# Transformer block: gated linear and differential attention, routed experts, gated embedding

A Trainium2 kernel in Tile, and a series of changes to it. Each change is traced through the code, then its result is given.

The kernel runs one block on 256 tokens of width 1024, held as two 128-row token tiles in `xh`. Weights stream from HBM through the `wst` pool and the tagged slots, those of the projections and the embedding gate are split into high and low float32r parts, and they feed matmuls that accumulate in two PSUM pools of four banks each, `psa` and `psb`. Experts run in groups of four; for the last two groups `down` and `scatter` write 256-column pieces of the result, and `turn` transposes each finished piece for the embedding-gate matmuls, which `gate` accumulates in four banks `pg[t, n]`. The tail applies a sigmoid, multiplies by `ple`, adds to `xh`, sums squares into `sso`, takes an inverse root into `ro` and stores the scaled rows. Semaphores follow from the accesses to tiles in the order in which the code issues them, and the `Ordered` wrappers keep an engine's instructions in program order while their `on` flag is set.

## The inputs

The reference program's inputs, by name, type and shape:

~~~text
x: float32 [1, 256, 1024]
p: float32 [1, 1, 256, 256]
positions: int32 [1, 256]
attn_norm: float32 [1, 1024]
w_in: float32 [1, 1024, 5136]
w_a2: float32 [1, 16, 256]
b_a: float32 [1, 256]
gla_norm: float32 [1, 128]
lambda_q1: float32 [1, 64]
lambda_k1: float32 [1, 64]
lambda_q2: float32 [1, 64]
lambda_k2: float32 [1, 64]
diff_subln: float32 [1, 128]
w_branch_a: float32 [1, 512, 1024]
w_branch_b: float32 [1, 512, 1024]
w_out: float32 [1, 1024, 1024]
ffn_norm: float32 [1, 1024]
w_router_group: float32 [1, 1024, 4]
b_router_group: float32 [1, 4]
w_router_expert: float32 [1, 1024, 32]
b_router_expert: float32 [1, 32]
w_gate: float32 [1, 32, 1024, 256]
w_up: float32 [1, 32, 1024, 256]
w_down: float32 [1, 32, 256, 1024]
w_ple: float32 [1, 256, 1024]
ple_norm: float32 [1, 1024]
w_ple_gate: float32 [1, 1024, 1024]
final_norm: float32 [1024]
~~~

## The kernel

This version passes the check below. Parts that the changes do not touch are left out, as marked.

~~~python
from contextlib import ExitStack
import numpy as np
import concourse.bass as bass
import concourse.tile as tile
from concourse import mybir
from concourse.masks import make_identity
from concourse._compat import with_exitstack
F32 = mybir.dt.float32
F32R = mybir.dt.float32r
BF16 = mybir.dt.bfloat16
I32 = mybir.dt.int32
U32 = mybir.dt.uint32
AF = mybir.ActivationFunctionType
ALU = mybir.AluOpType
AX = mybir.AxisListType
PSUM = bass.MemoryType.PSUM
P = 128
T = 256
NT = T // P
D = 1024
KC = D // P
EPS = 1e-6
LAMBDA_INIT = 0.2
NEG = -3.0e38
NE = 32
CAP = 32
NQ = NE // 4
FE = 256
NSLOT = 22
NFREE = NSLOT - 11
EVERY = 3
LATE = 2
WARM = 4, 4, 2, 1, 2, 2, 2
LAG = 7
DUM1, DUM2, DUM3 = 2, 3, 0
C_GQK, C_GV, C_GR, C_AL = 0, 512, 1024, 1536
C_DQ, C_DK, C_DV, C_GA, C_GB = 1552, 2064, 2576, 3088, 4112
class Ordered:
    def __init__(self, tc, engine):
        self.tc, self.engine, self.on = tc, engine, True
    def __getattr__(self, name):
        def call(*args, **kwargs):
            ins = getattr(self.engine, name)(*args, **kwargs)
            return self.tc.keep_in_program_order(ins) if self.on else ins
        return call
# ... lines 46 to 52 left out
):
# ... lines 54 to 57 left out
    cst = ctx.enter_context(tc.tile_pool(name="cst", bufs=1))
    slots = ctx.enter_context(tc.tile_pool(name="slots", bufs=1))
    psa = ctx.enter_context(tc.tile_pool(name="psa", bufs=4, space=PSUM))
    psb = ctx.enter_context(tc.tile_pool(name="psb", bufs=4, space=PSUM))
    stage = ExitStack()
    wst = stage.enter_context(tc.tile_pool(name="wst", bufs=3))
    def slot(k, shape, dtype, name):
        return slots.tile([P] + shape, dtype, tag=f"S{k}", name=name)
    def acc_bank(name):
        return psa.tile([P, 512], F32, tag="pa", name=name)
    def bank(name):
        return psb.tile([P, 512], F32, tag="pb", name=name)
    V, A, E, Y, Q = (Ordered(tc, e) for e in (nc.vector, nc.scalar, nc.tensor, nc.sync, nc.gpsimd))
    def col(t, a):
        return a[:, t:t + 1]
    xh = cst.tile([P, NT, D], F32, name="xh")
# ... lines 74 to 88 left out
    wr = cst.tile([P, KC, 40], F32, name="wr")
    brt = cst.tile([P, 40], F32, name="brt")
    warm = cst.tile([P, 1], F32, name="warm")
# ... lines 92 to 97 left out
    ident = cst.tile([P, P], F32, name="ident")
    make_identity(nc, ident)
    halfpi = cst.tile([P, 1], F32, name="halfpi")
# ... lines 101 to 111 left out
    ind = cst.tile([P, 2], F32, name="ind")
# ... lines 113 to 118 left out
    cmask = cst.tile([P, P], F32, name="cmask")
    Q.memset(cmask, 0.0)
    Q.affine_select(cmask, cmask, pattern=[[-1, P]], compare_op=ALU.is_ge, fill=NEG, base=0, channel_multiplier=1)
    iota = cst.tile([P, NE], F32, name="iota")
    Q.iota(iota, pattern=[[1, NE]], base=0, channel_multiplier=0, allow_small_or_imprecise_dtypes=True)
    def rsqrt_steps(y, ss, scale):
        n = y.shape[-1]
        v = cst.tile([P, 8], F32, tag="rs_v", name="rs_v", bufs=2)[:, 0:n]
        a = cst.tile([P, 8], F32, tag="rs_a", name="rs_a", bufs=2)[:, 0:n]
# ... lines 128 to 132 left out
        for _ in range(3):
# ... lines 134 to 136 left out
            else:
                V.tensor_tensor(a, y, y, ALU.mult)
                V.tensor_tensor(a, a, v, ALU.mult)
            V.scalar_tensor_tensor(y, a, 1.5, y, ALU.add, ALU.mult)
    def rsqrt(ss, n, scale, name):
        y = cst.tile([P, n], F32, tag=f"rs_{name}", name=f"{name}_y")
        for _ in rsqrt_steps(y, ss, scale):
            pass
        return y
# ... lines 146 to 148 left out
    for q in range(NQ):
        tiles += [("gu", q, k) for k in range(KC)] + [("d", q, j) for j in range(4) if q < NQ - LATE]
    for j in range(4):
        tiles += [("dq", NQ - LATE + c, j) for c in range(LATE)] + [("wg", 0, j)]
    wtiles = {}
    order = iter(range(len(tiles)))
    def slot_of(i):
        return ring[i] if i < len(ring) else ring2[(i - len(ring)) % len(ring2)]
    halves = []
    def refill(n=1, whole=True):
        for _ in range(n):
            i = next(order, None)
            if i is None:
                break
            wt = slot(slot_of(i), [4, 512], F32, f"wt{i}")
            flat = wt.rearrange("p a b -> p (a b)").rearrange("p (k n) -> p k n", k=2)
            kind, q, j = tiles[i]
            if kind == "gu":
                wtiles[tiles[i]] = wt
                for c, w in enumerate((w_gate, w_up)):
                    halves.append((wt[:, :, c * FE:(c + 1) * FE], w[4 * q:4 * q + 4, j * P:(j + 1) * P, :].rearrange("e p f -> p e f")))
            elif kind == "dq":
                dst = wt.rearrange("p a b -> p (a b)").rearrange("p (e n) -> p e n", e=8)
                wtiles[tiles[i]] = dst
                src = w_down[4 * q:4 * q + 4, :, j * 256:(j + 1) * 256].rearrange("e (k p) n -> p (e k) n", p=P)
                halves.extend((dst[:, 4 * e:4 * e + 4, :], src[:, 4 * e:4 * e + 4, :]) for e in range(2))
            else:
                wtiles[tiles[i]] = flat
                src = (w_down[4 * q + j] if kind == "d" else w_ple_gate[j * 256:(j + 1) * 256, :]).rearrange("(k p) n -> p k n", p=P)
                halves.extend([(flat, src)] if whole and kind == "d" else [(flat[:, k, :], src[:, k, :]) for k in range(2)])
        while whole and halves:
            Y.dma_start(*halves.pop(0))
    def split(hi, lo, src, gain):
        if gain is None:
            return (A.activation(hi, src, AF.Copy),
                    V.tensor_tensor(lo, src, hi.bitcast(F32), ALU.subtract))
        return (A.activation(hi, src, AF.Copy, scale=gain),
                V.scalar_tensor_tensor(lo, src, gain, hi.bitcast(F32), ALU.mult, ALU.subtract))
    xT = [slot(i, [KC, T], F32R, f"xT{i}") for i in range(2)]
    sinT = cst.tile([P, NT, 8], F32, name="sinT")
    cosT = cst.tile([P, NT, 8], F32, name="cosT")
    def wait(n):
        for _ in range(n):
            yield 1
    def small_loads():
        yield from wait(6)
        for dst, src in ((wa2, w_a2), (babc, b_a.to_broadcast([P, 256])), (vecs[0:8, :], ffn_norm[0].rearrange("(k p) -> k p", p=P)), (vecs[8:9, :], gla_norm), (vecs[9:10, :], diff_subln),
                         *((lams[:, j, :], l.to_broadcast([P, 64])) for j, l in enumerate((lambda_q1, lambda_k1, lambda_q2, lambda_k2)))):
            yield 1
            Y.dma_start(dst, src)
    def rope_steps():
# ... lines 200 to 207 left out
        MAGIC = 12582912.0
        Q.tensor_scalar(rnd, ang, float(np.float32(1.0 / (2 * np.pi))), MAGIC, ALU.mult, ALU.add)
        Q.tensor_scalar(rnd, rnd, MAGIC, None, ALU.subtract)
        c1 = 201.0 / 32.0
        c2 = 253.0 / 131072.0
        c3 = float(np.float32(2 * np.pi - c1 - c2))
        for c in (c1, c2, c3):
            Q.tensor_scalar(tmpa, rnd, -c, None, ALU.mult)
            Q.tensor_tensor(ang, ang, tmpa, ALU.add)
        Q.tensor_scalar(ang, ang, 3.1415925, -3.1415925, ALU.min, ALU.max)
        yield from wait(4)
# ... lines 219 to 226 left out
    def x_transposed():
        for q in range(2):
            for t in range(NT):
                xps[q, t] = bank(f"pxT{t}{q}")
                for j in range(4):
                    E.transpose(xps[q, t][:, j * P:(j + 1) * P], xh[:, t, (4 * q + j) * P:(4 * q + j + 1) * P], ident)
    def x_parts(k):
        q, j = k // 4, k % 4
        for t in range(NT):
            split(xT[0][:, k, t * P:(t + 1) * P], xT[1][:, k, t * P:(t + 1) * P], xps[q, t][:, j * P:(j + 1) * P], g_attn[:, k:k + 1])
    scr = cst.tile([P, P], BF16, name="scr")
    ssx = cst.tile([P, NT], F32, name="ssx")
    rstd = []
    ready = []
    def until(what):
        while what not in ready:
            yield 1
    def x_norm():
        yield from wait(4)
        for t in range(NT):
            yield 1
            A.activation(xsq, xh[:, t, :], AF.Square, accum_out=ssx[:, t:t + 1])
        rstd.append(cst.tile([P, NT], F32, name="rstd"))
        yield 1
        yield from rsqrt_steps(rstd[0], ssx, 1.0 / D)
        yield 1
        for t in range(NT):
            A.activation(gqk[t], gqk_acc[t], AF.Copy, scale=col(t, rstd[0]))
        ready.append("rstd")
    units, raws, parts, fill = [], {}, {}, list(range(NFREE))
    back, side = lanes = [[], []]
    def raw_load(i):
        if i < len(units) and i not in raws and i not in parts and i >= state["i"]:
            src, kc, n, name = units[i][0]
            raws[i] = wst.tile([P, kc, n], F32, tag="w_raw", name=f"{name}_r", bufs=4)
            Y.dma_start(raws[i], src.rearrange("(k p) n -> p k n", p=P))
    def part(i):
        if i < len(units) and i not in parts:
            src, kc, n, name = units[i][0]
            if i < KC:
                x_parts(i)
            parts[i] = [wst.tile([P, kc, n], F32R, tag=f"w_{c}", name=f"{name}_{c}") for c in "hl"]
            split(parts[i][0], parts[i][1], raws.pop(i), None)
    def step(n=1, lane=0):
        for _ in range(n):
            gens = lanes[lane]
            while gens:
                try:
                    waits[lane] = next(gens[0]) or 2
                    break
                except StopIteration:
                    gens.pop(0)
    def both(*gens):
        gens = list(gens)
        while gens:
            for g in list(gens):
                try:
                    next(g)
                except StopIteration:
                    gens.remove(g)
            yield 1
    def run(upto):
        while state["i"] < upto:
# ... lines 290 to 300 left out
            for lane in range(2):
                waits[lane] -= 1
                if waits[lane] <= 0:
                    waits[lane] = 2
                    step(lane=lane)
            if i >= KC and i % EVERY == EVERY - 1:
                if fill and not halves:
                    fill.pop()
                    refill(whole=False)
# ... lines 310 to 313 left out
    def mm3(acc, a, b, first, last):
        E.matmul(acc, a[0], b[0], start=first, stop=False)
        E.matmul(acc, a[1], b[0], start=False, stop=False)
        E.matmul(acc, a[0], b[1], start=False, stop=last)
    def stream(aT, nk, w, c0, name, done, mk=acc_bank):
        acc = []
        def emit(k):
            def f(ws):
                if k == 0:
                    acc.extend(mk(f"{name}_{t}") for t in range(NT))
                for t in range(NT):
                    mm3(acc[t], [a[:, k, t * P:(t + 1) * P] for a in aT], [w_[:, 0, :] for w_ in ws], k == 0, k == nk - 1)
            return f
        for k in range(nk):
            units.append(((w[k * P:(k + 1) * P, c0:c0 + 512], 1, 512, f"{name}_{k}"), emit(k),
                          (lambda: done(acc)) if k == nk - 1 else None))
    def proj(c0, dst, name, then=None):
        def done(acc):
            for t in range(NT):
                A.activation(dst[t], acc[t], AF.Copy, scale=col(t, rstd[0]))
            if then is not None:
                back.append(then())
        stream(xT, KC, w_in, c0, name, done)
    gq = slot(2, [4, 512], F32, "gq")
# ... lines 338 to 348 left out
    gains = cst.tile([P, 10], F32, name="gains")
    g_ffn, g_gla = gains[:, 0:8], gains[:, 8:9]
    g_diff = cst.tile([P, 1], F32, name="g_diff")
    nlam = cst.tile([P, 1], F32, name="nlam")
    def small_steps():
        pv = bank("pv2")
        E.transpose(pv[:, 0:10], vecs, ident[0:10, 0:10])
        V.tensor_copy(gains, pv[:, 0:10])
        V.tensor_scalar(g_diff, gains[:, 9:10], 1.0 - LAMBDA_INIT, None, ALU.mult)
        V.tensor_tensor(lams[:, 0::2, :], lams[:, 0::2, :], lams[:, 1::2, :], ALU.mult)
        V.tensor_reduce(lsum, lams[:, 0::2, :], AX.X, ALU.add)
        yield 1
        A.activation(lsum, lsum, AF.Exp)
        V.tensor_tensor(nlam, lsum[:, 1:2], lsum[:, 0:1], ALU.subtract)
        V.tensor_scalar(nlam, nlam, LAMBDA_INIT, None, ALU.subtract)
        yield 1
    back.append(both(rope_steps(), x_norm(), small_loads()))
    back.append(small_steps())
    pal = []
    def forget(k0):
        def f(ws):
            if k0 == 0:
                pal.append(acc_bank("pal"))
            for k in range(k0, k0 + 4):
                mm3(pal[0][:, 0:T], [w[:, k - k0, :] for w in ws], [a[:, k, :] for a in xT], k == 0, k == KC - 1)
            if k0:
                V.tensor_copy(alT, pal[0][0:16, 0:T])
        return f
    def log_gate():
        yield from until("rstd")
        for t in range(NT):
            pl = bank(f"pl{t}")
            E.matmul(pl[:, 0:256], alT[:, t * P:(t + 1) * P], wa2, start=True, stop=True)
            V.scalar_tensor_tensor(xl[:, t, :], pl[:, 0:256], col(t, rstd[0]), babc, ALU.mult, ALU.add)
        A.activation(la, xl, AF.Abs)
        A.activation(la, la, AF.Exp, scale=-1.0)
        yield 2
        A.activation(la, la, AF.Ln, bias=1.0)
        yield 3
        V.scalar_tensor_tensor(la, xl, 0.0, la, ALU.min, ALU.subtract)
        ready.append("la")
    for k0 in range(0, KC, 4):
        units.append(((w_in[k0 * P:(k0 + 4) * P, C_AL:C_AL + P], 4, P, f"w_al{k0}"), forget(k0),
                      (lambda: side.append(log_gate())) if k0 else None))
    gla = slot(3, [2048], F32, "gla")
    sts = gla[:, 0:1536].rearrange("p (i h j v) -> p i h j v", i=3, h=2, j=2)
    qd = gla[:, 1536:2048].rearrange("p (i n) -> p i n", i=2)
    glb = slot(4, [4, 4, P], F32, "glb")
    osl = slot(6, [4, 4, P], F32, "osl")
    oa, ob = [osl[:, t] for t in range(NT)], [osl[:, 2 + t] for t in range(NT)]
    decT = cst.tile([P, 2, 2 * NT], F32, name="decT")
    states = [None]
    Q.memset(gla[:, 0:1536], 0.0)
    Q.memset(glb[:, 0:2], 0.0)
    attT, qdT = [glb[:, t] for t in range(NT)], []
    ssa = cst.tile([P, NT, 4], F32, name="ssa")
    def gla_steps():
        yield from until("la")
        for t in range(NT):
            pb = bank(f"pb{t}")
            E.matmul(pb[:, 0:256], tri, la[:, t, :], start=True, stop=True)
            E.matmul(pb[:, 256:512], tru, la[:, t, :], start=True, stop=True)
            pd = bank(f"pd{t}")
            for hp in range(2):
                E.matmul(pd[:, 2 * hp:2 * hp + 2], la[:, t, hp * P:(hp + 1) * P], ind, start=True, stop=True)
            A.activation(decT[:, :, 2 * t:2 * t + 2], pd[:, 0:4].rearrange("p (h c) -> p h c", h=2), AF.Exp)
            A.activation(eb[:, 0, :], pb[:, 0:256], AF.Exp)
            A.activation(eb[:, 1, :], pb[:, 0:256], AF.Exp, scale=-1.0)
            A.activation(eb[:, 2, :], pb[:, 256:512], AF.Exp)
            V.scalar_tensor_tensor(qd[:, 0, :], gqk[t][:, 0:256], 0.125, eb[:, 0, :], ALU.mult, ALU.mult)
            V.tensor_tensor(qd[:, 1, :], gqk[t][:, 256:512], eb[:, 1, :], ALU.mult)
            Q.tensor_tensor(ke, gqk[t][:, 256:512], eb[:, 2, :], ALU.mult)
            yield
            pq = bank(f"pq{t}")
            for i in range(2):
                for hp in range(2):
                    E.transpose(pq[:, (2 * i + hp) * P:(2 * i + hp + 1) * P], qd[:, i, hp * P:(hp + 1) * P], ident)
            qkT = glb[:, 2 + t].rearrange("p (a b) c -> p a b c", a=2)
            V.tensor_copy(glb[:, 2 + t], pq.rearrange("p (a c) -> p a c", a=4))
            qdT.append(qkT)
            yield
            for j in range(2):
# ... lines 431 to 435 left out
            yield 1
            for c in range(2 if t < NT - 1 else 1):
                rc = slice(64 * c, 64 * c + 64)
                pu = bank(f"pu{t}{c}")
# ... lines 440 to 443 left out
                for j in range(2):
                    r = slice(64 * j, 64 * j + 64)
                    for hp in range(2):
                        src = pu[r, hp * P:(hp + 1) * P]
                        if states[-1] is None:
                            V.tensor_copy(st[r, hp, j, :], src)
                        else:
                            V.scalar_tensor_tensor(st[r, hp, j, :], states[-1][r, hp, j, :],
                                                           decT[r, hp, 2 * t + c:2 * t + c + 1], src, ALU.mult, ALU.add)
                states.append(st)
            yield
        for t in range(NT):
            po = bank(f"po{t}")
            cs = [c for c in range(2) if states[2 * t + c] is not None]
            def intra(h, c=None):
                r = slice(0, P) if c is None else slice(64 * c, 64 * c + 64)
                E.matmul(po[r, h * P:(h + 1) * P], attT[t][:, h, r], gv[t][:, h * P:(h + 1) * P], start=h == 0,
                                 stop=h == 3 and c not in cs)
            for h in range(3):
                intra(h)
# ... lines 464 to 469 left out
            for h in range(4):
                A.activation(scr, po[:, h * P:(h + 1) * P], AF.Square, accum_out=ssa[:, t, h:h + 1])
            V.tensor_copy(oa[t].rearrange("p h v -> p (h v)"), po)
            yield 1
        fill.append(0)
    proj(C_GV, gv, "gv", gla_steps)
    dqk_s = slot(7, [NT, 2, 8, 64], F32, "dqk")
# ... lines 477 to 479 left out
    ssb = cst.tile([P, NT, 4], F32, name="ssb")
    def rotate():
        for t in range(NT):
# ... lines 483 to 491 left out
            Q.tensor_tensor(x1, rt[0], rt[1], ALU.subtract)
            Q.tensor_tensor(x2, rt[2], rt[3], ALU.add)
        return diff_steps()
    def diff_steps():
# ... lines 496 to 507 left out
        mx = cst.tile([P, NT, 8], F32, name="mx")
        sm = cst.tile([P, NT, 8], F32, name="sm")
        def scores(t):
            nk, s = t + 1, ss[t]
            per = 512 // (nk * P)
            for g in range(8 // per):
# ... lines 514 to 519 left out
                pv3 = pp.rearrange("p (j k) -> p j k", j=per)
                sl = s[:, g * per:(g + 1) * per, :]
                if nk > 1:
                    A.activation(sl[:, :, 0:(nk - 1) * P], pv3[:, :, 0:(nk - 1) * P], AF.Copy)
                V.tensor_tensor(sl[:, :, (nk - 1) * P:], pv3[:, :, (nk - 1) * P:], cmask.unsqueeze(1).to_broadcast([P, per, P]), ALU.add)
                V.tensor_reduce(mx[:, t, g * per:(g + 1) * per], sl, AX.X, ALU.max)
                V.tensor_scalar(mx[:, t, g * per:(g + 1) * per], mx[:, t, g * per:(g + 1) * per], -0.125, None, ALU.mult)
                yield 1
        def exps(t):
            for hc in range(8):
                A.activation(ss[t][:, hc, :], ss[t][:, hc, :], AF.Exp, scale=0.125, bias=mx[:, t, hc:hc + 1], accum_out=sm[:, t, hc:hc + 1])
                if hc % 2:
                    yield 1
        def weights(t):
            s = ss[t]
            V.reciprocal(sm[:, t], sm[:, t])
            V.tensor_scalar(sm[:, t, 4:8], sm[:, t, 4:8], nlam, None, ALU.mult)
            for h in range(4):
                V.tensor_scalar(s[:, 4 + h, :], s[:, 4 + h, :], sm[:, t, 4 + h:5 + h], None, ALU.mult)
                V.scalar_tensor_tensor(s[:, h, :], s[:, h, :], sm[:, t, h:h + 1], s[:, 4 + h, :], ALU.mult, ALU.add)
                yield 1
        def outputs(t):
# ... lines 542 to 555 left out
            for h in range(4):
                A.activation(scr, po[:, h * P:(h + 1) * P], AF.Square, accum_out=ssb[:, t, h:h + 1])
                if h == 1:
                    yield 1
            fill.append(0)
            yield 1
        yield from scores(0)
# ... lines 563 to 573 left out
    def gate_r(acc):
        for t in range(NT):
            A.activation(sr[t], acc[t], AF.Copy, scale=col(t, rstd[0]))
        back.append(head_steps(1))
    def gate_ab(b, n):
        def done(acc):
            if b == n == 0:
                sgr.append(slot(7, [NT, 512], F32, "sgr"))
                A.activation(sgr[0], dvs[:, 2:4, :], AF.Sigmoid)
                side.append(head_steps(0))
            for t in range(NT):
                A.activation(sg[t][:, b, n * 512:(n + 1) * 512], acc[t], AF.Sigmoid, scale=col(t, rstd[0]))
        return done
    oTs, sgr = {}, []
    def head_steps(b):
        o, ss = ((oa, ssa), (ob, ssb))[b]
        r = cst.tile([P, 4 * NT], F32, name=f"ro{b}")
# ... lines 591 to 601 left out
        for t in range(NT):
            pt = bank(f"poT{t}{b}")
            for h in range(4):
                E.transpose(pt[:, h * P:(h + 1) * P], o[t][:, h, :], ident)
            sl = [oT[:, i, :, t * P:(t + 1) * P] for i in range(2)]
            split(sl[0], sl[1], pt.rearrange("p (h t) -> p h t", h=4), (g_gla, g_diff)[b])
            yield 2 - b
    stream(xT, KC, w_in, C_GR, "gr", gate_r)
# ... lines 610 to 626 left out
    def branch(b, n):
        def done(acc):
            for t in range(NT):
                sl = sg[t][:, b, n * 512:(n + 1) * 512]
                V.tensor_tensor(sl, acc[t], sl, ALU.mult)
            if b == 1:
                back.append(merge_steps(n))
        return done
    def merge_steps(n):
        if n == 0:
            mT.extend(slot(i, [KC, T], F32R, f"mT{i}") for i in range(2))
        for t in range(NT):
            sl = sg[t][:, 0, n * 512:(n + 1) * 512]
            V.tensor_tensor(sl, sl, sg[t][:, 1, n * 512:(n + 1) * 512], ALU.add)
        yield 3
# ... lines 642 to 655 left out
    def out_unit(k, n):
        def f(ws):
            if k == 0 and n == 0:
                accw.extend([acc_bank(f"wo{m}_{t}") for m in range(2)] for t in range(NT))
            if k == KC - 1 and n == 0:
                accw.append(ws)
                return
            ms = [(n, ws)] if k < KC - 1 else [(0, accw.pop()), (1, ws)]
            for t in range(NT):
                for m, w in ms:
                    mm3(accw[t][m], [a[:, k, t * P:(t + 1) * P] for a in mT], [w_[:, 0, :] for w_ in w], k == 0, k == KC - 1)
        return f
# ... lines 668 to 674 left out
    ss2 = cst.tile([P, NT, 2], F32, name="ss2")
    ph1 = {}
    def h1_half(t, n):
        sl = xh[:, t, n * 512:(n + 1) * 512]
        V.tensor_tensor(sl, accw[t][n], sl, ALU.add)
        ph1[t, n] = bank(f"ph1T{t}{n}")
        for j in range(4):
            k = 4 * n + j
            E.transpose(ph1[t, n][:, j * P:(j + 1) * P], xh[:, t, k * P:(k + 1) * P], ident)
    def h1_square(t, n):
        A.activation(accw[t][n], xh[:, t, n * 512:(n + 1) * 512], AF.Square, scale=1.0 / 32, accum_out=ss2[:, t, n:n + 1])
# ... lines 686 to 694 left out
    wk = ctx.enter_context(tc.tile_pool(name="wk", bufs=1))
    scr = wk.tile([P, D], BF16, name="scr2")
    def xg_tile(name):
        return wk.tile([P, KC, P], F32, tag="xg", name=name)
    def ys_tile(name):
        return wk.tile([P, D], F32, tag="ys", name=name)
    onesb = wk.tile([P, P], BF16, name="onesb")
    Q.memset(onesb, 1.0)
    trib = wk.tile([P, P], BF16, name="trib")
    Q.affine_select(trib, onesb, pattern=[[1, P]], compare_op=ALU.is_ge, fill=0.0, base=0, channel_multiplier=-1)
    def transposed(dst, t, name):
        for q in range(2):
            pt = bank(f"{name}{t}{q}")
            for j in range(4):
                k = 4 * q + j
                E.transpose(pt[:, j * P:(j + 1) * P], xh[:, t, k * P:(k + 1) * P], ident)
            V.tensor_tensor(dst[:, 4 * q:4 * q + 4, :], pt.rearrange("p (k t) -> p k t", k=4),
                                    g_ffn[:, 4 * q:4 * q + 4].unsqueeze(2).to_broadcast([P, 4, P]), ALU.mult)
    lg = wk.tile([P, NT, 40], F32, name="lg")
    Mb = wk.tile([P, NT, NE], BF16, name="Mb")
    comb = wk.tile([P, NT, NE], F32, name="comb")
    rk = wk.tile([P, NT, NE], F32, name="rk")
    h1T = [xg_tile("h1T0"), ys_tile("h1T1").rearrange("p (k s) -> p k s", k=KC)]
    prs = [acc_bank(f"pr{t}") for t in range(NT)]
    rstd2 = wk.tile([P, NT], F32, name="rstd2")
    mhalf = wk.tile([P, 1], F32, name="mhalf")
    Q.memset(mhalf, -0.5)
    def inv_root(y, ms):
        V.scalar_tensor_tensor(y, ms[:, 0:1], EPS, ms[:, 1:2], ALU.add, ALU.add)
        Q.tensor_tensor(y, y, mhalf, ALU.pow)
# ... lines 725 to 734 left out
    def sm(shape, name, dt=F32):
        return wk.tile([P] + shape, dt, name=f"r_{name}")
# ... lines 737 to 741 left out
    def one_hot(q, t):
        if q not in dfs:
            dfs[q] = wk.tile([P, NT, 4, CAP], F32, tag="df", name=f"df{q}")
            pqs[q] = wk.tile([P, NT, 4 * CAP], F32, tag="pq", name=f"pq{q}")
        df = dfs[q][:, t]
        yield V.tensor_tensor(df, rk[:, t, 4 * q:4 * q + 4].unsqueeze(2).to_broadcast([P, 4, CAP]),
                              iota[:, 0:CAP].unsqueeze(1).to_broadcast([P, 4, CAP]), ALU.subtract)
        yield V.tensor_scalar(pqs[q][:, t, :], df.rearrange("p e s -> p (e s)"), 1.0, col(t, rstd2), ALU.is_equal, ALU.mult)
    def gather(q, t):
        if q not in pgs:
            pgs[q] = [bank(f"pxg{q}{kk}") for kk in range(2)]
        for kk in range(2):
            for j in range(4):
                k = 4 * kk + j
                E.matmul(pgs[q][kk][:, j * P:(j + 1) * P], xh[:, t, k * P:(k + 1) * P], pqs[q][:, t, :],
                         start=t == 0 and j == 0, stop=t == NT - 1 and j == 3)
                yield 1
# ... lines 759 to 781 left out
    def keep_warm(n):
        idle = bank("idle") if n else None
        for _ in range(n):
            E.matmul(idle[:, 0:P], ident, ident, start=True, stop=True)
# ... lines 786 to 793 left out
    def late():
# ... lines 795 to 804 left out
        V.tensor_tensor(oh, oh, pe.unsqueeze(3).to_broadcast([P, NT, 2, NE]), ALU.mult)
        V.tensor_tensor(comb, oh[:, :, 0, :], oh[:, :, 1, :], ALU.add)
    def counts():
        pc = bank("pc")
        for t in range(NT):
            E.matmul(pc[:, 0:NE], onesb, Mb[:, t, :], start=t == 0, stop=t == NT - 1)
        cmax = wk.tile([P, 1], F32, name="cmax")
        over = wk.tile([P, 1], I32, name="over")
        V.tensor_reduce(cmax, pc[:, 0:NE], AX.X, ALU.max)
        V.tensor_scalar(over, cmax, CAP + 0.5, None, ALU.is_gt)
        return over
    def overflow():
        flag = nc.values_load(counts()[0:1, 0:1], min_val=0, max_val=1)
        with tc.If(flag > 0):
            cw = wk.tile([P, NT, NE], F32, name="ov_cw")
# ... lines 820 to 823 left out
            pb4 = [bank(f"ov_p{i}") for i in range(4)]
            wt2 = scr.bitcast(F32)
            hT = wk.tile([P, 4, P], F32, tag="hT", name="ov_hT").rearrange("p (f t) s -> p f (t s)", f=2)
            hh = wk.tile([P, FE], F32, tag="hs", name="ov_h")
# ... lines 828 to 849 left out
    def ple_steps():
# ... lines 851 to 859 left out
        one = wk.tile([64, P], F32, name="one")
# ... lines 861 to 874 left out
        sse = wk.tile([P, NT, 2], F32, name="sse")
        for t in range(NT):
            for n in range(2):
                pe = bank(f"ple{t}{n}")
                for k in range(2):
                    E.matmul(pe, pT[:, k, t * P:(t + 1) * P], wpl[:, k, n * 512:(n + 1) * 512], start=k == 0, stop=k == 1)
                A.activation(scr[:, 0:512], pe, AF.Square, accum_out=sse[:, t, n:n + 1])
                V.tensor_copy(ple[:, t, n * 512:(n + 1) * 512], pe)
            yield
        V.tensor_tensor(sse[:, :, 0:1], sse[:, :, 0:1], sse[:, :, 1:2], ALU.add)
        rse = rsqrt(sse[:, :, 0:1].rearrange("p t o -> p (t o)"), NT, 1.0 / D, "re")
        for t in range(NT):
# ... lines 887 to 891 left out
    def experts_in(q):
        pw = wk.tile([P, NT, 4, CAP], F32, tag="pw", name=f"pw{q}")
# ... lines 894 to 910 left out
        for k in range(KC):
            wt = wtiles.pop(("gu", q, k))
            for j in range(4):
                E.matmul(ph[32 * j:32 * j + 32, :], xg[:, k, 32 * j:32 * j + 32], wt[:, j, :],
                                 start=k == 0, stop=k == KC - 1)
            if not (q == 1 and 3 <= k <= 6):
                refill()
            elif k == 6:
                next(own)
            if q == NQ - 1 and k >= 5:
                E.on = True
                keep_warm(WARM[k - 5])
        hs = wk.tile([P, 256], F32, tag="hs", name=f"hs{q}")
        if q == NQ - 1:
            A.on = True
        late_one = q >= NQ - LATE
        pt = bank(f"phT{q}")
        if late_one:
# ... lines 929 to 939 left out
        if late_one:
            V.scalar_tensor_tensor(hs, hs, wsl[q], ph[:, 256:512], ALU.mult, ALU.mult)
        else:
            V.tensor_tensor(hs, hs, ph[:, 256:512], ALU.mult)
            for t in range(NT):
# ... lines 945 to 951 left out
        else:
            hTs[q] = wk.tile([P, 4, P], F32, tag="hT", name=f"hT{q}")
            V.tensor_copy(hTs[q].rearrange("p a b -> p (a b)"), pt)
    for q in range(NQ - LATE):
        experts_in(q)
        hT = hTs[q]
# ... lines 958 to 971 left out
        for t in range(NT):
            for n in range(2):
                E.matmul(yp[t][n], hT[:, 2 + t, :], ys[:, n * 512:(n + 1) * 512], start=q == 0, stop=q == NQ - LATE - 1)
        if q == 0:
            overflow()
        if q == 3:
            back.append(own)
        step(2)
    while back:
        step()
    rows, ple = kept
    one1 = wk.tile([P, 1], F32, name="one1")
    Q.memset(one1, 1.0)
    last_h, last_o = ys_tile("hT_last"), wk.tile([P, 4, P], F32R, tag="hT", name="oT_last")
    for c in range(LATE):
        q = NQ - LATE + c
        hTs[q] = last_h[:, c * 256:(c + 1) * 256].rearrange("p (a s) -> p a s", a=2)
        oTs_[q] = last_o[:, 2 * c:2 * c + 2, :]
        wsl[q] = wk.tile([P, 1], F32, name=f"wsl{q}")
    for q in range(NQ - LATE, NQ):
        experts_in(q)
    for t in range(NT):
        for n in range(2):
            sl = xh[:, t, n * 512:(n + 1) * 512]
            V.tensor_tensor(sl, yp[t][n], sl, ALU.add)
    V.on = A.on = E.on = Q.on = True
    h2T = [slot((ring[15], ring[17])[c], [KC, T], F32R, f"h2T{c}") for c in range(2)]
    first = tiles.index(("gu", NQ - 1, 6))
    ysb = wk.tile([P, 2, 2, 256], F32R, tag="xg", name="ys_last")
    pg, wgs = {}, {}
    def outs_of(c, i):
        return [ysb[:, (LATE * i + c) % 2, j, :] for j in range(2)]
    def down(c, i):
        q = NQ - LATE + c
        wt, py = wtiles.pop(("dq", q, i)), bank(f"pyq{c}{i}")
        for f in range(2):
            for e in range(4):
                E.matmul(py[32 * e:32 * e + 32, 0:256], hTs[q][:, f, 32 * e:32 * e + 32], wt[:, 2 * e + f, :],
                         start=f == 0, stop=f == 1)
        split(*outs_of(c, i), py[:, 0:256], None)
    def scatter(c, i):
        if c == 0:
            pzs[i] = bank(f"pz{i}")
        for t in range(NT):
            for j, y in enumerate(outs_of(c, i)):
                E.matmul(pzs[i][:, t * 256:(t + 1) * 256], oTs_[NQ - LATE + c][:, t, :], y,
                         start=c == t == j == 0, stop=c == LATE - 1 and t == j == 1)
        if c == LATE - 1:
            sl = xh[:, :, i * 256:(i + 1) * 256]
            V.tensor_tensor(sl, pzs[i].rearrange("p (t n) -> p t n", t=NT), sl, ALU.add)
    def wg_parts(i):
        raw = wtiles.pop(("wg", 0, i))
        wgs[i] = [slot(slot_of(first + 2 * i + c), [2, D], F32R, f"wg{i}{c}") for c in range(2)]
        for k in range(2):
            A.activation(wgs[i][0][:, k, :], raw[:, k, :], AF.Copy)
        return [lambda k=k: V.tensor_tensor(wgs[i][1][:, k, :], raw[:, k, :], wgs[i][0][:, k, :].bitcast(F32), ALU.subtract)
                for k in range(2)]
    def turn(i):
        pt = bank(f"ph2T{i}")
        for j in range(2):
            for t in range(NT):
                E.transpose(pt[:, j * T + t * P:j * T + (t + 1) * P], xh[:, t, (2 * i + j) * P:(2 * i + j + 1) * P], ident)
        los = wg_parts(i)
        los[0]()
        split(*[h[:, 2 * i:2 * i + 2, :].rearrange("p k t -> p (k t)") for h in h2T], pt, None)
        los[1]()
    def gate(i, k, c, t, n):
        if (t, n) not in pg:
            pg[t, n] = acc_bank(f"pg{t}{n}")
        E.matmul(pg[t, n], h2T[c == 1][:, 2 * i + k, t * P:(t + 1) * P], wgs[i][c == 2][:, k, n * 512:(n + 1) * 512],
                 start=i == k == c == 0, stop=i == 3 and k == 1 and c == 2)
    pzs = {}
    for c in range(LATE):
        down(c, 0)
        keep_warm(WARM[4 + c])
        scatter(c, 0)
    turn(0)
    for i in range(3):
        g = [(i, k, c, t, n) for c in range(3) for k in range(2) for t in range(NT) for n in range(2)]
        order = (((6, lambda: down(0, i + 1)), (6, lambda: scatter(0, i + 1)), (2, lambda: down(1, i + 1)),
                  (4, lambda: scatter(1, i + 1)), (4, lambda: turn(i + 1)), (2, None)) if LATE == 2 else
                 ((3, lambda: down(0, i + 1)), (4, lambda: scatter(0, i + 1)), (1, lambda: down(1, i + 1)),
                  (4, lambda: scatter(1, i + 1)), (0, lambda: down(2, i + 1)), (4, lambda: scatter(2, i + 1)),
                  (4, lambda: turn(i + 1)), (4, None)))
        for count, then in order:
            for _ in range(count):
                gate(*g.pop(0))
            if then:
                then()
    sgs = slot(slot_of(first + 9), [NT, D], F32, "sgs")
    sso = wk.tile([P, NT, 3], F32, name="sso")
    ro = [wk.tile([P, 1], F32, name=f"ro_{t}") for t in range(NT)]
    pieces = [(0, 0, 512, 0), (0, 512, 1024, 1), (1, 0, 512, 0), (1, 512, 768, 1), (1, 768, 1024, 2)]
    def sig(t, a, b, j):
        A.activation(sgs[:, t, a:b], pg[t, a // 512][:, a % 512:a % 512 + b - a], AF.Sigmoid)
    def mul(t, a, b, j):
        V.tensor_tensor(sgs[:, t, a:b], sgs[:, t, a:b], ple[:, t, a:b], ALU.mult)
    def add(t, a, b, j):
        V.tensor_tensor(xh[:, t, a:b], xh[:, t, a:b], sgs[:, t, a:b], ALU.add)
    def square(t, a, b, j):
        A.activation(scr[:, 0:b - a], xh[:, t, a:b], AF.Square, scale=1.0 / 32, accum_out=sso[:, t, j:j + 1])
    def normed(t, n):
        cs = slice(n * 512, (n + 1) * 512)
        Q.tensor_tensor(sgs[:, t, cs], xh[:, t, cs], rows[:, 1, cs], ALU.mult)
    def scaled(t, n):
        sl = sgs[:, t, n * 512:(n + 1) * 512]
        A.activation(sl, sl, AF.Copy, scale=ro[t])
        A.dma_start(outs[t * P:(t + 1) * P, n * 512:(n + 1) * 512], sl)
    def finished(t, n):
        sl = xh[:, t, n * 512:(n + 1) * 512]
        V.scalar_tensor_tensor(sl, sl, ro[t], rows[:, 1, n * 512:(n + 1) * 512], ALU.mult, ALU.mult)
        Y.dma_start(outs[t * P:(t + 1) * P, n * 512:(n + 1) * 512], sl)
    for t in range(NT):
        for n in range(2):
            for c, k in ((0, 0), (0, 1), (1, 0), (1, 1), (2, 0), (2, 1)):
                gate(3, k, c, t, n)
    b00, b01, b10, h0, h1 = pieces
    for f, p_ in ((sig, b00), (mul, b00), (add, b00), (sig, b01), (mul, b01), (add, b01), (square, b00), (sig, b10), (mul, b10),
                  (square, b01), (sig, h0), (sig, h1), (add, b10), (mul, h0), (square, b10), (mul, h1), (add, h0), (square, h0),
                  (add, h1), (square, h1)):
        if (f, p_) == (add, b10):
            inv_root(ro[0], sso[:, 0, 0:2])
        if (f, p_) == (square, h1):
            finished(0, 0)
            V.tensor_tensor(sso[:, 1, 0:1], sso[:, 1, 0:1], sso[:, 1, 1:2], ALU.add)
        f(*p_)
        if f is add and p_ in (b01, b10):
            normed(p_[0], p_[1] // 512)
    scaled(0, 1)
    inv_root(ro[1], sso[:, 1, 0:3:2])
    scaled(1, 0)
    finished(1, 1)
_INS = ['x', 'p', 'positions', 'attn_norm', 'w_in', 'w_a2', 'b_a', 'gla_norm', 'lambda_q1', 'lambda_k1',
        'lambda_q2', 'lambda_k2', 'diff_subln', 'w_branch_a', 'w_branch_b', 'w_out', 'ffn_norm',
        'w_router_group', 'b_router_group', 'w_router_expert', 'b_router_expert', 'w_gate', 'w_up', 'w_down',
        'w_ple', 'ple_norm', 'w_ple_gate', 'final_norm']
_OUTS = [((1, 256, 1024), 'float32')]
def kernel(**inputs):
    import numpy as _np
    import concourse.bacc as _bacc
    import concourse.tile as _tile
    from concourse import mybir as _mybir
    from concourse.bass_utils import run_bass_kernel_spmd as _run
    nc = _bacc.Bacc("TRN2", target_bir_lowering=False, num_devices=1)
    arrays, args = {}, []
    for name in _INS:
        a = _np.ascontiguousarray(inputs[name])
        arrays[f"in_{name}_dram"] = a
        args.append(nc.dram_tensor(f"in_{name}_dram", a.shape, _mybir.dt.from_np(a.dtype), kind="ExternalInput").ap())
    for i, (shape, dtype) in enumerate(_OUTS):
        dt = _mybir.dt.from_np(_np.dtype(dtype))
        args.append(nc.dram_tensor(f"out_{i}_dram", shape, dt, kind="ExternalOutput").ap())
    with _tile.TileContext(nc) as tc:
        kernel_body(tc, *args)
    r = _run(nc, [arrays], core_ids=[0])
    got = tuple(r.results[0][f"out_{i}_dram"] for i in range(len(_OUTS)))
    return got[0]
~~~

## The check

Each version is built for the chip and then run in the instruction-level simulator with its race detector on. The run must end, and the outputs must be finite and agree with the reference within bounds. A version can fail by a data race (a PSUM bank conflict among them), a semaphore race, a deadlock, NaN or inf, wrong values, a read of memory that it has not written, or a refusal by the build. The simulator fills memory that was never written with NaN and refuses most reads of bytes that still belong to an earlier tile. Tile gives a tile its slot at its first write; tiles of one tag take their slots in the order in which the code first writes them, while other ready work may be reordered; a deadlock over slots is found when the kernel is built.

## Change 1, to the kernel above

~~~diff
--- before.py
+++ after.py
@@ -1048,11 +1048,8 @@
     turn(0)
     for i in range(3):
         g = [(i, k, c, t, n) for c in range(3) for k in range(2) for t in range(NT) for n in range(2)]
-        order = (((6, lambda: down(0, i + 1)), (6, lambda: scatter(0, i + 1)), (2, lambda: down(1, i + 1)),
-                  (4, lambda: scatter(1, i + 1)), (4, lambda: turn(i + 1)), (2, None)) if LATE == 2 else
-                 ((3, lambda: down(0, i + 1)), (4, lambda: scatter(0, i + 1)), (1, lambda: down(1, i + 1)),
-                  (4, lambda: scatter(1, i + 1)), (0, lambda: down(2, i + 1)), (4, lambda: scatter(2, i + 1)),
-                  (4, lambda: turn(i + 1)), (4, None)))
+        order = ((3, lambda: down(0, i + 1)), (5, lambda: scatter(0, i + 1)), (2, lambda: down(1, i + 1)),
+                 (5, lambda: scatter(1, i + 1)), (5, lambda: turn(i + 1)), (4, None))
         for count, then in order:
             for _ in range(count):
                 gate(*g.pop(0))
@@ -1070,6 +1067,9 @@
         V.tensor_tensor(xh[:, t, a:b], xh[:, t, a:b], sgs[:, t, a:b], ALU.add)
     def square(t, a, b, j):
         A.activation(scr[:, 0:b - a], xh[:, t, a:b], AF.Square, scale=1.0 / 32, accum_out=sso[:, t, j:j + 1])
+    def square_v(t, a, b, j):
+        V.scalar_tensor_tensor(scr[:, 512:512 + b - a], xh[:, t, a:b], 1.0 / D, xh[:, t, a:b], ALU.mult, ALU.mult,
+                               accum_out=sso[:, t, j:j + 1])
     def normed(t, n):
         cs = slice(n * 512, (n + 1) * 512)
         Q.tensor_tensor(sgs[:, t, cs], xh[:, t, cs], rows[:, 1, cs], ALU.mult)
@@ -1081,24 +1081,24 @@
         sl = xh[:, t, n * 512:(n + 1) * 512]
         V.scalar_tensor_tensor(sl, sl, ro[t], rows[:, 1, n * 512:(n + 1) * 512], ALU.mult, ALU.mult)
         Y.dma_start(outs[t * P:(t + 1) * P, n * 512:(n + 1) * 512], sl)
-    for t in range(NT):
-        for n in range(2):
-            for c, k in ((0, 0), (0, 1), (1, 0), (1, 1), (2, 0), (2, 1)):
-                gate(3, k, c, t, n)
+    for banks in (((0, 0), (0, 1)), ((1, 0),), ((1, 1),)):
+        for c in range(3):
+            for t, n in banks:
+                for k in range(2):
+                    gate(3, k, c, t, n)
     b00, b01, b10, h0, h1 = pieces
     for f, p_ in ((sig, b00), (mul, b00), (add, b00), (sig, b01), (mul, b01), (add, b01), (square, b00), (sig, b10), (mul, b10),
                   (square, b01), (sig, h0), (sig, h1), (add, b10), (mul, h0), (square, b10), (mul, h1), (add, h0), (square, h0),
-                  (add, h1), (square, h1)):
-        if (f, p_) == (add, b10):
-            inv_root(ro[0], sso[:, 0, 0:2])
-        if (f, p_) == (square, h1):
-            finished(0, 0)
-            V.tensor_tensor(sso[:, 1, 0:1], sso[:, 1, 0:1], sso[:, 1, 1:2], ALU.add)
+                  (add, h1), (square_v, h1)):
         f(*p_)
         if f is add and p_ in (b01, b10):
             normed(p_[0], p_[1] // 512)
+        if (f, p_) == (mul, b10):
+            inv_root(ro[0], sso[:, 0, 0:2])
+    V.tensor_tensor(sso[:, 1, 0:1], sso[:, 1, 0:1], sso[:, 1, 1:2], ALU.add)
+    inv_root(ro[1], sso[:, 1, 0:3:2])
     scaled(0, 1)
-    inv_root(ro[1], sso[:, 1, 0:3:2])
+    finished(0, 0)
     scaled(1, 0)
     finished(1, 1)
 _INS = ['x', 'p', 'positions', 'attn_norm', 'w_in', 'w_a2', 'b_a', 'gla_norm', 'lambda_q1', 'lambda_k1',
~~~

The change redistributes the gate matmuls between down, scatter and turn, regroups the last gates by bank, adds square_v on the vector engine, and moves both inv_root calls and finished(0, 0). Two things are to be checked: whether both columns of sso[:, 0, 0:2] are written before inv_root(ro[0]) reads them, and whether each pg bank still receives all its gate matmuls before sig reads it.

`inv_root` opens with `V.scalar_tensor_tensor(y, ms[:, 0:1], EPS, ms[:, 1:2], ALU.add, ALU.add)`, so the call on `sso[:, 0, 0:2]` reads columns 0 and 1 of the first token tile. Their only writers are the `accum_out` of (square, b00), with j = 0, and of (square, b01), with j = 1; no memset touches `sso`.

The sequence runs `(square, b00), (sig, b10), (mul, b10), (square, b01)`, and the new call follows `f(*p_)` for (mul, b10). Column 0 is written by then, while column 1 is written one entry later. A read gets no wait on a write that the code issues after it. The tile took its slot at the write of column 0, so the bytes of column 1 still belong to an earlier tile and the read is refused. A chip would compute `ro[0]` from those stale bytes.

The `pg` banks are complete: 3 + 5 + 2 + 5 + 5 + 4 = 24 gates per `i`, then 12 + 6 + 6, six per bank, ending at c = 2, k = 1.

Verdict: it reads memory that it has not written, or goes out of bounds.

Result: the version read memory that it had not written, or went out of bounds.

~~~text
RuntimeError: Attempt to read data for sbuf tensor sso_3731 (id: 610) accessed memory that's potentially conflicting with
  - wo0_7_l_2111 (line 268, id: 414)
~~~

## Change 2, to the kernel above

~~~diff
--- before.py
+++ after.py
@@ -1081,10 +1081,11 @@
         sl = xh[:, t, n * 512:(n + 1) * 512]
         V.scalar_tensor_tensor(sl, sl, ro[t], rows[:, 1, n * 512:(n + 1) * 512], ALU.mult, ALU.mult)
         Y.dma_start(outs[t * P:(t + 1) * P, n * 512:(n + 1) * 512], sl)
-    for t in range(NT):
-        for n in range(2):
-            for c, k in ((0, 0), (0, 1), (1, 0), (1, 1), (2, 0), (2, 1)):
-                gate(3, k, c, t, n)
+    for banks in (((0, 0), (0, 1)), ((1, 0),), ((1, 1),)):
+        for c in range(3):
+            for t, n in banks:
+                for k in range(2):
+                    gate(3, k, c, t, n)
     b00, b01, b10, h0, h1 = pieces
     for f, p_ in ((sig, b00), (mul, b00), (add, b00), (sig, b01), (mul, b01), (add, b01), (square, b00), (sig, b10), (mul, b10),
                   (square, b01), (sig, h0), (sig, h1), (add, b10), (mul, h0), (square, b10), (mul, h1), (add, h0), (square, h0),
~~~

The change reissues the last 24 gate matmuls grouped by PSUM bank, interleaving the two banks of the first token tile and then taking the other two in turn. Two things are to be checked: whether every (t, n) bank of pg still receives each of its six (c, k) products exactly once, and whether the matmul carrying stop is the last one into its bank.

The new loops issue 3 × 2 × 2 = 12 gates for the banks (0, 0) and (0, 1), then 3 × 1 × 2 = 6 for (1, 0) and 6 for (1, 1), 24 in all. Within one bank c runs over 0, 1, 2 and k over 0, 1 inside it. Each bank therefore gets its six (c, k) pairs once, in the order (0, 0), (0, 1), (1, 0), (1, 1), (2, 0), (2, 1) that the old tuple listed.

`stop` is set for `i == 3 and k == 1 and c == 2`, the sixth pair, so it closes each bank. `start` needs i = 0, so no gate here begins a group. Interleaving (0, 0) with (0, 1) is harmless because each `pg` tile is 512 fp32, one whole 2 KiB bank; the Trainium skill's page "PSUM — Partial Sum Buffer" states that accumulation bits are cleared only in the bank that a first matmul writes. Each `sig` is issued after all 24 gates and waits for the six into its own bank.

Verdict: it passes the check.

Result: the version passed the check.

## Change 3, on top of change 2

~~~diff
--- before.py
+++ after.py
@@ -1048,11 +1048,8 @@
     turn(0)
     for i in range(3):
         g = [(i, k, c, t, n) for c in range(3) for k in range(2) for t in range(NT) for n in range(2)]
-        order = (((6, lambda: down(0, i + 1)), (6, lambda: scatter(0, i + 1)), (2, lambda: down(1, i + 1)),
-                  (4, lambda: scatter(1, i + 1)), (4, lambda: turn(i + 1)), (2, None)) if LATE == 2 else
-                 ((3, lambda: down(0, i + 1)), (4, lambda: scatter(0, i + 1)), (1, lambda: down(1, i + 1)),
-                  (4, lambda: scatter(1, i + 1)), (0, lambda: down(2, i + 1)), (4, lambda: scatter(2, i + 1)),
-                  (4, lambda: turn(i + 1)), (4, None)))
+        order = ((3, lambda: down(0, i + 1)), (5, lambda: scatter(0, i + 1)), (2, lambda: down(1, i + 1)),
+                 (5, lambda: scatter(1, i + 1)), (5, lambda: turn(i + 1)), (4, None))
         for count, then in order:
             for _ in range(count):
                 gate(*g.pop(0))
@@ -1070,13 +1067,16 @@
         V.tensor_tensor(xh[:, t, a:b], xh[:, t, a:b], sgs[:, t, a:b], ALU.add)
     def square(t, a, b, j):
         A.activation(scr[:, 0:b - a], xh[:, t, a:b], AF.Square, scale=1.0 / 32, accum_out=sso[:, t, j:j + 1])
+    def square_v(t, a, b, j):
+        V.scalar_tensor_tensor(scr[:, 512:512 + b - a], xh[:, t, a:b], 1.0 / D, xh[:, t, a:b], ALU.mult, ALU.mult,
+                               accum_out=sso[:, t, j:j + 1])
     def normed(t, n):
         cs = slice(n * 512, (n + 1) * 512)
         Q.tensor_tensor(sgs[:, t, cs], xh[:, t, cs], rows[:, 1, cs], ALU.mult)
     def scaled(t, n):
         sl = sgs[:, t, n * 512:(n + 1) * 512]
         A.activation(sl, sl, AF.Copy, scale=ro[t])
-        A.dma_start(outs[t * P:(t + 1) * P, n * 512:(n + 1) * 512], sl)
+        Y.dma_start(outs[t * P:(t + 1) * P, n * 512:(n + 1) * 512], sl)
     def finished(t, n):
         sl = xh[:, t, n * 512:(n + 1) * 512]
         V.scalar_tensor_tensor(sl, sl, ro[t], rows[:, 1, n * 512:(n + 1) * 512], ALU.mult, ALU.mult)
~~~

The change uses one order table for the gate matmuls, defines square_v without calling it, and moves the output DMA in scaled from the A queue to the Y queue. Two things are to be checked: whether the six counts issue all 24 entries of g with turn(i + 1) after scatter(1, i + 1), and whether Y.dma_start in scaled reads sgs only after A.activation has written it.

The counts 3, 5, 2, 5, 5 and 4 add up to 24, the length of `g`, so each trip issues every gate. Twenty gates precede `turn(i + 1)` and four follow it. `scatter(1, i + 1)` stands one entry before `turn(i + 1)`; with c = 1 = `LATE - 1` it adds `pzs` into `xh[:, :, i * 256:(i + 1) * 256]` for its own index. `turn` then transposes the columns from `(2 * i + j) * P` on, the same 256 columns, so its reads come after that write and wait for it.

In `scaled`, `A.activation(sl, sl, AF.Copy, scale=ro[t])` writes `sl`, and the next line, `Y.dma_start(...)`, reads the same slice of `sgs`. The access record makes the transfer wait for the activation on whichever queue issues it. The Y queue gains no circle: the stores for (0, 0), (0, 1), (1, 0) and (1, 1) each wait only for work that the code issued earlier. `square_v` is defined but emits nothing.

Verdict: it passes the check.

Result: the version passed the check.

## Change 4, on top of change 3

~~~diff
--- before.py
+++ after.py
@@ -1089,17 +1089,16 @@
     b00, b01, b10, h0, h1 = pieces
     for f, p_ in ((sig, b00), (mul, b00), (add, b00), (sig, b01), (mul, b01), (add, b01), (square, b00), (sig, b10), (mul, b10),
                   (square, b01), (sig, h0), (sig, h1), (add, b10), (mul, h0), (square, b10), (mul, h1), (add, h0), (square, h0),
-                  (add, h1), (square, h1)):
-        if (f, p_) == (add, b10):
+                  (add, h1), (square_v, h1)):
+        f(*p_)
+        if f is add and p_ in (b00, b01, b10):
+            normed(p_[0], p_[1] // 512)
+        if (f, p_) == (sig, h0):
             inv_root(ro[0], sso[:, 0, 0:2])
-        if (f, p_) == (square, h1):
-            finished(0, 0)
-            V.tensor_tensor(sso[:, 1, 0:1], sso[:, 1, 0:1], sso[:, 1, 1:2], ALU.add)
-        f(*p_)
-        if f is add and p_ in (b01, b10):
-            normed(p_[0], p_[1] // 512)
+    V.tensor_tensor(sso[:, 1, 0:1], sso[:, 1, 0:1], sso[:, 1, 1:2], ALU.add)
+    inv_root(ro[1], sso[:, 1, 0:3:2])
     scaled(0, 1)
-    inv_root(ro[1], sso[:, 1, 0:3:2])
+    finished(0, 0)
     scaled(1, 0)
     finished(1, 1)
 _INS = ['x', 'p', 'positions', 'attn_norm', 'w_in', 'w_a2', 'b_a', 'gla_norm', 'lambda_q1', 'lambda_k1',
~~~

The change calls square_v for the last piece, adds a normed call for b00, moves inv_root(ro[0]) after (sig, h0), and places finished(0, 0) after the loop. Two things are to be checked: whether normed(0, 0) overwrites sgs[:, 0, 0:512] only after add has read it, and whether every sso column read by the two inv_root calls has been written by then.

For b00 = `(0, 0, 512, 0)` the loop runs `f(*p_)` first, so `add` has read `sgs[:, 0, 0:512]` into `xh` before `normed(0, 0)` is issued. The Q instruction then reads that `xh` slice and overwrites the `sgs` slice, and both accesses make it wait for the V addition. Nothing reads the product later: `scaled` is called with (0, 1) and (1, 0) only, and `finished(0, 0)` scales `xh` itself, in a write that waits for Q's read.

`inv_root(ro[0], ...)` fires after (sig, h0). (square, b00) and (square, b01) both stand before that entry, so columns 0 and 1 of the first token tile are written. For the second tile, (square, b10) writes column 0, (square, h0) column 1 and (square_v, h1) column 2, all inside the loop. `square_v` scales by `1.0 / D`, which is the square of the 1/32 in `square`, so column 2 gets the same sum. The `V.tensor_tensor` after it folds column 1 into column 0, and `sso[:, 1, 0:3:2]` takes columns 0 and 2. `scaled` and `finished` come after the `ro` entries that they use.

Verdict: it passes the check.

Result: the version passed the check.
